# Two-layer gated linear attention and RWKV model with FFN and MoE

A Trainium2 kernel in Tile, and a series of changes to it. Each change is traced through the code, then its result is given.

The kernel runs a two-layer model over 256 tokens: `mixer` joins a gated linear attention path and an RWKV path, and `ffn` and `moe` supply the feed-forward parts. Most weights stream by DMA into tiles of tag "raw", `split` turns the projection weights into an F32R high and low part on ScalarE and VectorE, and TensorE accumulates three products per block into PSUM. In layer 0, `start` forms the first ten input products one contraction block at a time while the modulation is still being computed, and keeps the `win0` blocks in the slots of later mixer tiles. Order comes from semaphores generated from the tile accesses, and a tile takes its slot at its first write, once the earlier tile of that slot is released by all of its readers. Modulation groups come from a generator that `feed` advances and `need` drives until the required group is present.

## The inputs

The reference program's inputs, by name, type and shape:

~~~text
x: float32 [1, 256, 1024]
c: float32 [1, 1024]
w_ada: float32 [2, 1024, 6144]
b_ada: float32 [2, 6144]
ln1_g: float32 [2, 1024]
ln2_g: float32 [2, 1024]
w_in: float32 [2, 1024, 6928]
gla_alpha_up: float32 [2, 16, 512]
gla_alpha_b: float32 [2, 512]
gla_norm_g: float32 [2, 1024]
gla_w_o: float32 [2, 1024, 1024]
rwkv_mu: float32 [2, 1792]
rwkv_w0: float32 [2, 512]
rwkv_w2: float32 [2, 64, 512]
rwkv_a0: float32 [2, 512]
rwkv_a2: float32 [2, 64, 512]
rwkv_g2: float32 [2, 128, 512]
rwkv_k_k: float32 [2, 512]
rwkv_k_a: float32 [2, 512]
rwkv_r_k: float32 [2, 8, 64]
rwkv_lnx_g: float32 [2, 512]
rwkv_lnx_b: float32 [2, 512]
rwkv_w_o: float32 [2, 512, 1024]
w_out: float32 [2, 1024, 1024]
ffn_w1: float32 [1, 1024, 2816]
ffn_w3: float32 [1, 1024, 2816]
ffn_w2: float32 [1, 2816, 1024]
moe_router: float32 [1, 1024, 8]
moe_w1: float32 [1, 8, 1024, 3584]
moe_w3: float32 [1, 8, 1024, 3584]
moe_w2: float32 [1, 8, 3584, 1024]
lnf_g: float32 [1024]
~~~

## The kernel

This version passes the check below. Parts that the changes do not touch are left out, as marked.

~~~python
import math
from contextlib import ExitStack
import numpy as np
import concourse.bass as bass
import concourse.tile as tile
from concourse import mybir
F32 = mybir.dt.float32
F32R = mybir.dt.float32r
I32 = mybir.dt.int32
BF16 = mybir.dt.bfloat16
AF = mybir.ActivationFunctionType
ALU = mybir.AluOpType
AX = mybir.AxisListType
PSUM = bass.MemoryType.PSUM
P = 128
T = 256
D = 1024
KC = 8
L = 2
FFN = 2816
NF = FFN // P
MF = 3584
NJ = MF // 512
NE = 8
NPRE = 10
C_DECAY = 0.5 * math.exp(-0.5)
VEC = [("b_ada", 48), ("ln1", 8), ("ln2", 8), ("alpha_b", 4), ("norm_g", 8), ("mu", 14), ("w0", 4), ("a0", 4),
       ("k_k", 4), ("k_a", 4), ("r_k", 4), ("lnx_g", 4), ("lnx_b", 4)]
VOFF = {}
_o = 0
for _n, _w in VEC:
    VOFF[_n] = (_o, _o + _w)
    _o += _w
NVEC = _o
CST = [("ident", 128), ("one", 1), ("blk", 128), ("amask", 128), ("iota", 128), ("rev", 8), ("trilx", 128)]
COFF = {}
_o = 0
for _n, _w in CST:
    COFF[_n] = (_o, _o + _w)
    _o += _w
NCST = _o
NCST1 = COFF["trilx"][0]
GATE_SEQ = [("q", 0), ("k", 0), ("a", 0), ("a", 1), ("q", 1), ("k", 1), ("a", 2), ("a", 3), ("g", 0), ("g", 1),
            ("q", 2), ("k", 2), ("a", 4), ("a", 5), ("g", 2), ("g", 3), ("q", 3), ("k", 3), ("a", 6), ("a", 7),
            ("g", 4), ("g", 5), ("g", 6), ("g", 7)]
def constants():
    c = np.zeros((P, NCST), np.float32)
    def put(n, a):
        c[:a.shape[0], COFF[n][0]:COFF[n][0] + a.shape[1]] = a
    i = np.arange(P)
    put("ident", np.eye(P))
    put("one", np.ones((P, 1)))
    put("blk", (i[:, None] // 64 == i[None, :] // 64).astype(np.float32))
    s, t = i[:, None] % 64, i[None, :] % 64
    put("amask", np.where(i[None, :] < 64, s < t, s <= t).astype(np.float32))
    put("trilx", (i[:, None] < i[None, :]).astype(np.float32))
    put("iota", np.broadcast_to(i[None, :], (P, P)))
    put("rev", np.broadcast_to(8 - np.arange(8)[None, :], (P, 8)))
    gmask = ((s <= t) & (i[:, None] // 64 == i[None, :] // 64)).astype(np.int32)
    smask = np.broadcast_to((np.arange(T) % 64 != 0).astype(np.float32), (P, T))
    return c, np.ascontiguousarray(gmask), np.ascontiguousarray(smask)
def mtiles(w):
    k, m = w.shape[-2:]
    w = w.reshape(w.shape[:-2] + (k // P, P, m // P, P))
    n = w.ndim
    return np.transpose(w, tuple(range(n - 4)) + (n - 3, n - 2, n - 4, n - 1))
def cols(a):
    return np.swapaxes(a.reshape(a.shape[:-1] + (-1, P)), -1, -2)
def pack(inp):
    f = {k: np.asarray(v) for k, v in inp.items()}
    o = {}
    o["xT"] = np.ascontiguousarray(f["x"].reshape(T, KC, P).transpose(2, 1, 0))
    o["cT"] = np.ascontiguousarray(f["c"].reshape(KC, P).T)
    o["lnf"] = np.ascontiguousarray(f["lnf_g"].reshape(KC, P).T)
    mu = f["rwkv_mu"]
    r, wd, k, v, ad, gd = np.split(mu, np.cumsum([512, 64, 512, 512, 64]), axis=-1)
    mus = np.concatenate([r, k, v, wd, ad, gd], -1)
    parts = [f["b_ada"], f["ln1_g"], f["ln2_g"], f["gla_alpha_b"], f["gla_norm_g"], mus, f["rwkv_w0"], f["rwkv_a0"],
             f["rwkv_k_k"], f["rwkv_k_a"], f["rwkv_r_k"].reshape(L, 512), f["rwkv_lnx_g"], f["rwkv_lnx_b"]]
    o["vec"] = np.ascontiguousarray(np.concatenate([cols(a) for a in parts], -1))
    o["wada"] = f["w_ada"]
    w = f["w_in"]
    q, kk, vv, g, pa, r, wd, k2, v2, ad, gd, ga, gb = np.split(
        w, np.cumsum([512, 512, 1024, 1024, 16, 512, 64, 512, 512, 64, 128, 1024]), axis=-1)
    tl = {n: mtiles(a) for n, a in dict(q=q, k=kk, g=g, r=r, K=k2, V=v2, W=np.concatenate([wd, ad], -1), G=gd, a=ga,
                                        b=gb).items()}
    seq = [("W", 0), ("G", 0)]
    for i in range(4):
        seq += [("r", i), ("K", i), ("V", i)]
    seq += [(n, i) for n, i in GATE_SEQ] + [("b", i) for i in range(8)]
    t = np.stack([tl[n][:, :, i] for n, i in seq], 1)
    t = t.reshape(L, len(seq) // 2, 2, P, KC * P).transpose(0, 1, 3, 2, 4)
    o["win"] = np.ascontiguousarray(t).reshape(L, len(seq) // 2, P, 2048)
    o["win0"] = np.ascontiguousarray(t[0, :NPRE // 2].reshape(NPRE // 2, P, 2, KC, P).transpose(3, 1, 0, 2, 4)).reshape(
        KC, P, NPRE * P)
    a = f["w_ada"][0, :, :2 * D].reshape(2, 4, P, 2, 4, 2, P).transpose(4, 0, 2, 1, 3, 5, 6)
    o["wad0"] = np.ascontiguousarray(a).reshape(4, 2, P, 2048)
    vt = vv.reshape(L, 2, 4, P, 2, 512).transpose(0, 4, 1, 3, 2, 5)
    o["wv"] = np.ascontiguousarray(vt).reshape(L, 4, P, 2048)
    o["wpa"] = np.ascontiguousarray(pa.reshape(L, KC, P, 16).transpose(0, 2, 1, 3)).reshape(L, P, 128)
    o["wsm"] = np.ascontiguousarray(np.concatenate([np.concatenate([f["rwkv_w2"], f["rwkv_a2"]], 1), f["rwkv_g2"]], 2))
    o["alpha"] = f["gla_alpha_up"]
    def units(w, n):
        t = mtiles(w)
        l, _, m, k, _ = t.shape
        return np.ascontiguousarray(t.reshape(l, P, m // n, n, k * P).transpose(0, 2, 1, 3, 4)).reshape(
            l, m // n, P, n * k * P)
    o["wog"] = units(f["gla_w_o"], 2)
    o["wor"] = units(f["rwkv_w_o"], 4)
    o["wout"] = units(f["w_out"], 2)
    a, b = mtiles(f["ffn_w1"])[0], mtiles(f["ffn_w3"])[0]
    o["f13"] = np.ascontiguousarray(np.stack([a, b], 2).transpose(1, 0, 2, 3, 4)).reshape(NF, P, 2048)
    o["f2"] = np.ascontiguousarray(f["ffn_w2"][0].reshape(NF // 2, 2, P, D).transpose(0, 2, 1, 3)).reshape(
        NF // 2, P, 2048)
    o["router"] = np.ascontiguousarray(f["moe_router"][0].reshape(KC, P, NE).transpose(1, 0, 2)).reshape(P, KC * NE)
    m1, m3 = [f[n][0].reshape(NE, KC, P, NJ, 512).transpose(0, 3, 2, 1, 4).reshape(NE, NJ, 1, P, 4096)
              for n in ("moe_w1", "moe_w3")]
    m2 = f["moe_w2"][0].reshape(NE, NJ, 4, P, D).transpose(0, 1, 3, 2, 4).reshape(NE, NJ, 1, P, 4096)
    o["moe"] = np.concatenate([m1, m3, m2], 2)
    o["cst"], o["gmask"], o["smask"] = constants()
    return o
class K:
    def __init__(self, tc, A, ctx):
        self.tc, self.nc, self.A, self.ctx = tc, tc.nc, A, ctx
        self.cp = ctx.enter_context(tc.tile_pool(name="cp", bufs=1))
        self.ps = ctx.enter_context(tc.tile_pool(name="ps", bufs=1, space=PSUM))
        self.side = None
    def pj(self):
        return self.ps.tile([P, 512], F32, name="pj", bufs=3)
    def pc(self):
        return self.ps.tile([P, 512], F32, name="pc", bufs=2)
    def pg(self):
        return self.ps.tile([P, 512], F32, name="pg", bufs=2)
    def load_consts(self):
        nc, A, cp = self.nc, self.A, self.cp
        self.x = cp.tile([P, KC, T], F32, name="x")
        self.c = cp.tile([P, KC], F32, name="c")
        nc.sync.dma_start(self.c, A["cT"])
        nc.scalar.dma_start(self.x, A["xT"])
        self.vec = cp.tile([P, L, NVEC], F32, name="vec")
        nc.sync.dma_start(self.vec, A["vec"].rearrange("l p n -> p l n"))
        self.cst = cp.tile([P, NCST1], F32, name="cst")
        nc.scalar.dma_start(self.cst, A["cst"][:, :NCST1])
        self.bf = cp.tile([P, 2, P], BF16, name="bf")
        nc.gpsimd.memset(self.bf[:, 1], 1.0)
        self.router = cp.tile([P, KC * NE], F32, name="router")
        self.gmask = cp.tile([P, P], I32, name="gmask")
        self.smask = cp.tile([P, T], F32, name="smask")
        self.lnf = cp.tile([P, KC], F32, name="lnf")
        self.mod = [cp.tile([P, 48], F32, name=f"mod{l}") for l in range(L)]
        self.sbd = [cp.tile([P, 4, P], F32, name=f"sbd{i}") for i in range(2)]
        for s in self.sbd:
            nc.gpsimd.memset(s, 0.0)
        self.att = cp.tile([P, 2, P], F32, name="att0"), cp.tile([P, 2, P], F32, name="att1")
        for a in self.att:
            nc.gpsimd.memset(a, 0.0)
        self.c32 = cp.tile([P, KC, 32], F32, name="c32")
        sg = cp.tile([P, KC], F32, name="csg")
        nc.scalar.activation(sg, self.c, AF.Silu)
        nc.vector.tensor_copy(self.c32, sg[:, :, None].to_broadcast([P, KC, 32]))
    def load_late(self):
        nc, A = self.nc, self.A
        nc.scalar.dma_start(self.gmask, A["gmask"])
        nc.scalar.dma_start(self.smask, A["smask"])
        nc.scalar.dma_start(self.lnf, A["lnf"])
        nc.scalar.dma_start(self.router, A["router"])
        tri = self.cp.tile([P, P], F32, name="dg")
        nc.scalar.dma_start(tri, A["cst"][:, NCST1:])
        nc.vector.tensor_copy(self.bf[:, 0], tri)
    def k(self, n):
        a, b = COFF[n]
        return self.cst[:, a:b]
    def v(self, l, n, i=None):
        a, b = VOFF[n]
        if i is None:
            return self.vec[:, l, a:b]
        return self.vec[:, l, a + i:a + i + 1]
    def ada_units(self, l, g):
        nc = self.nc
        ps = self.ps.tile([P, 512], F32, name="ada")
# ... lines 181 to 190 left out
        rows = self.cp.tile([P, T], F32, name="arows")
        nc.scalar.activation(rows, ps[:, :T], AF.Copy)
        pt = self.ps.tile([P, 512], F32, name="ada")
# ... lines 194 to 202 left out
    def need(self, l, g):
        while self.have < l * 6 + g:
            self.feed()
    def feed(self, n=1):
        for _ in range(n):
            next(self.ada, None)
    def gain(self, l, which):
        self.need(l, 1 if which == 1 else 4)
        nc = self.nc
        A = self.cp.tile([P, KC], F32, name=f"gain{which}{l}")
        o = 8 if which == 1 else 32
        nc.vector.scalar_tensor_tensor(A, self.mod[l][:, o:o + 8], 1.0, self.v(l, f"ln{which}"), ALU.add, ALU.mult)
        sh = self.mod[l][:, 0:8] if which == 1 else self.mod[l][:, 24:32]
        return A, sh
    def stat_start(self):
        self.ss = self.pc()
    def stat(self, kc, pair=False, sq=None):
        nc = self.nc
        if sq is None:
            sq = self.cp.tile([P, T], F32, name="sq", bufs=2)
# ... lines 223 to 228 left out
        for tt in range(2):
            nc.tensor.matmul(self.ss[:, tt:tt + 1], sq[:, tt * P:(tt + 1) * P], self.k("one"),
                             start=kc < 2 - (not pair) and tt == 0, stop=kc == KC - 1, skip_group_check=True)
    def rsq(self, src, n, scale=None, eps=None, floor=None):
        nc = self.nc
        w = self.cp.tile([P, 3, 16], F32, name="rsq", bufs=2)
        m, y, t = [w[:, i, :n] for i in range(3)]
        if floor is None:
            nc.vector.tensor_scalar(m, src, scale, eps, ALU.mult, ALU.add)
        else:
            nc.vector.tensor_scalar(m, src, floor, None, ALU.max)
        nc.vector.tensor_scalar(y.bitcast(I32), m.bitcast(I32), -0.5, float(0x5f200000), ALU.mult, ALU.add)
        for a, b in RSQ:
            nc.vector.tensor_tensor(t, y, y, ALU.mult)
            nc.vector.scalar_tensor_tensor(t, t, b, m, ALU.mult, ALU.mult)
            nc.vector.scalar_tensor_tensor(y, t, a, y, ALU.add, ALU.mult)
        return y
    def spread(self, out, cols):
        n = len(cols[0])
        for tt in range(2):
            for i, c in enumerate(cols[tt]):
                s = slice(i * P // n, (i + 1) * P // n)
                self.nc.tensor.matmul(out[s, tt * P:(tt + 1) * P], c.to_broadcast([P, P // n]), self.k("ident"),
                                      start=True, stop=True)
    def rstd(self):
        y = self.rsq(self.ss[:, :2], 2, 1.0 / D, 1e-6)
        rs = self.pc()[:, :T]
        self.spread(rs, [[y[:, 0:1]], [y[:, 1:2]]])
        return rs
    def split(self, src):
        nc = self.nc
        w = src.shape[-1]
        hi = self.st.tile([P, 512], F32R, name="hi", bufs=SPLIT_BUFS)
        lo = self.st.tile([P, 512], F32R, name="lo", bufs=SPLIT_BUFS)
        nc.scalar.activation(hi[:, :w], src, AF.Copy)
        nc.vector.tensor_tensor(lo[:, :w], src, hi[:, :w].bitcast(F32), ALU.subtract)
        return hi, lo
    def raw(self, ap, side=False):
        if side and self.side:
            w = self.side.tile([P, 2048], F32, name="raw2", bufs=4)
        else:
            w = self.st.tile([P, 2048], F32, name="raw", bufs=RAW_BUFS)
        self.nc.sync.dma_start(w if len(ap.shape) == 2 else w.rearrange("p (a n) -> p a n", a=ap.shape[1]), ap)
        return w
    def project(self, w, act):
        nc = self.nc
        nk = w.shape[-1] // P
        o = self.pj()[:, :T]
        ah, al = act
        for g in range(0, nk, 4):
            hi, lo = self.split(w[:, g * P:(g + 4) * P])
            for i in range(4):
                kc = g + i
                s = slice(i * P, i * P + P)
                nc.tensor.matmul(o, hi[:, s], ah[:, kc, :], start=kc == 0, stop=False)
                nc.tensor.matmul(o, hi[:, s], al[:, kc, :], start=False, stop=False)
                nc.tensor.matmul(o, lo[:, s], ah[:, kc, :], start=False, stop=kc == nk - 1)
        return o
    def norm_split(self, kcs, gain, sh, rs, hh, hl, tmp):
        nc = self.nc
        for kc in kcs:
            t = tmp()
            nc.vector.scalar_tensor_tensor(t, self.x[:, kc, :], gain[:, kc:kc + 1], rs, ALU.mult, ALU.mult)
            nc.scalar.activation(hh[:, kc, :], t, AF.Identity, bias=sh[:, kc:kc + 1])
            nc.vector.scalar_tensor_tensor(hl[:, kc, :], t, sh[:, kc:kc + 1], hh[:, kc, :].bitcast(F32),
                                           ALU.add, ALU.subtract)
RSQ = ((1.68185903, -0.70388303), (1.5 + 4.755e-7, -0.5 - 1.585e-7))
RAW_BUFS = 3
SPLIT_BUFS = 5
R_BUFS = 6
G_BUFS = 9
MOE_BUFS = 10
def start(k, dp, hh, hl, tmp):
    nc, A = k.nc, k.A
    ps = k.rstd()
    rs = dp.tile([P, 512], F32, name="mis")[:, :T]
    nc.scalar.activation(rs, ps, AF.Copy)
    gain = k.cp.tile([P, KC], F32, name="gain10")
    ident, mod, b, ln = k.k("ident"), k.mod[0], k.v(0, "b_ada"), k.v(0, "ln1")
    slots = iter(("O", "UV", "BT", "TT", "AR", "ta", "BK", "vt"))
    acc = [k.pj() for _ in range(3)] + [k.pg() for _ in range(2)]
    wa, wi = {}, {}
    def load(a, i):
        if a == 0:
            w = dp.tile([P, 4096], F32, name="big")
            wa[a] = w[:, :2048], w[:, 2048:]
            for h in range(2):
                nc.sync.dma_start(wa[a][h], A["wad0"][a, h])
        elif a < 4:
            wa[a] = [k.raw(A["wad0"][a, h]) for h in range(2)]
        if i >= 0:
            for kc in (2 * i, 2 * i + 1):
                wi[kc] = dp.tile([P, 2048], F32, name=next(slots))[:, :NPRE * P]
                nc.sync.dma_start(wi[kc], A["win0"][kc])
    def scale(a):
        ps = k.ps.tile([P, 512], F32, name="ada")
        for h in range(2):
            for i in range(4):
                for j in range(4):
                    nc.tensor.matmul(ps[32 * j:32 * j + 32, :P], k.c32[:, 4 * h + i, :],
                                     wa[a][h][:, (4 * i + j) * P:(4 * i + j + 1) * P], start=h + i == 0,
                                     stop=h * i == 3)
        rows = k.cp.tile([P, T], F32, name="arows")[:, :P]
        nc.scalar.activation(rows, ps[:, :P], AF.Copy)
        pt = k.ps.tile([P, 512], F32, name="ada")
        nc.tensor.transpose(pt[:, :P], rows, ident)
        for g in (1, 0):
            s = slice(8 * g + 2 * a, 8 * g + 2 * a + 2)
            nc.vector.tensor_tensor(mod[:, s], pt[:, 64 * g:64 * g + 64:32], b[:, s], ALU.add)
        s = slice(2 * a, 2 * a + 2)
        nc.vector.scalar_tensor_tensor(gain[:, s], mod[:, 8 + 2 * a:10 + 2 * a], 1.0, ln[:, s], ALU.add, ALU.mult)
        k.norm_split((2 * a, 2 * a + 1), gain, mod[:, 0:8], rs, hh, hl, tmp)
    def products(kc):
        for g in range(0, NPRE, 4):
            hi, lo = k.split(wi[kc][:, g * P:min(g + 4, NPRE) * P])
            for m in range(g, min(g + 4, NPRE)):
                o = acc[m // 2][:, m % 2 * T:m % 2 * T + T]
                q = slice((m - g) * P, (m - g + 1) * P)
                nc.tensor.matmul(o, hi[:, q], hh[:, kc, :], start=kc == 0 and m % 2 == 0, stop=False,
                                 skip_group_check=True)
                nc.tensor.matmul(o, hi[:, q], hl[:, kc, :], start=False, stop=False, skip_group_check=True)
                nc.tensor.matmul(o, lo[:, q], hh[:, kc, :], start=False, stop=kc == KC - 1, skip_group_check=True)
    load(0, -1)
    scale(0)
    for a in range(4):
        load(a + 1, a)
        if a < 3:
            scale(a + 1)
        products(2 * a)
        products(2 * a + 1)
    return {m: acc[m // 2][:, m % 2 * T:m % 2 * T + T] for m in range(NPRE)}
def mixer(k, l):
    tc, nc, A = k.tc, k.nc, k.A
    ctx = ExitStack()
    dp = ctx.enter_context(tc.tile_pool(name=f"mix{l}", bufs=1, reuse_waits="tile"))
    def t1(w=T):
        return dp.tile([P, w], F32, name="t1" if w == T else f"t{w}", bufs=R_BUFS if w == T else 1)
    def g1(w=T):
        return dp.tile([P, w], F32, name="g1", bufs=G_BUFS)
    V = lambda n, i: k.v(l, n, i)
    ident, blk = k.k("ident"), k.k("blk")
    sm = dp.tile([P, 1024], F32, name="sm")
    al = dp.tile([16, 512], F32, name="al")
    wpa = dp.tile([P, P], F32, name="wpa")
    dv = dp.tile([P, 26], F32, name="dv")
    hh = dp.tile([P, KC, T], F32R, name="hh")
    hl = dp.tile([P, KC, T], F32R, name="hl")
    pre = {} if l else start(k, dp, hh, hl, t1)
    nc.sync.dma_start(sm, A["wsm"][l])
    nc.sync.dma_start(al, A["alpha"][l])
    nc.sync.dma_start(wpa, A["wpa"][l])
    if not l:
        k.load_late()
    omu, hw0, ha0, oka = dv[:, 0:14], dv[:, 14:18], dv[:, 18:22], dv[:, 22:26]
    nc.vector.tensor_scalar(omu, k.v(l, "mu"), -1.0, 1.0, ALU.mult, ALU.add)
    nc.vector.tensor_scalar(dv[:, 14:22], k.vec[:, l, VOFF["w0"][0]:VOFF["a0"][1]], 0.5, None, ALU.mult)
    nc.vector.tensor_scalar(oka, k.v(l, "k_a"), -1.0, 1.0, ALU.mult, ALU.add)
    sgd = dp.tile([P, T], F32, name="sgd")
    pas = dp.tile([16, T], F32, name="pas")
    PC = dp.tile([P, 4, 4], F32, name="PC")
    O = dp.tile([P, 8, T], F32, name="O")
    big = dp.tile([P, 4096], F32, name="big")
    ff = dp.tile([P, 4, T], F32, name="ff")
    UV = dp.tile([P, 4, 8, 64], F32, name="UV")
    bv = dp.tile([P, 4, T], F32, name="bv")
    mis = dp.tile([P, 512], F32, name="mis")
    BT = dp.tile([P, 4, 512], F32, name="BT")
    TT = dp.tile([P, 32, 64], F32, name="TT")
    TW = dp.tile([P, 32, 32], F32, name="TW")
    zt = dp.tile([P, 240], F32, name="zt")
    AR = dp.tile([P, 4, 4, 2, 64], F32, name="AR")
    if l:
        gain, sh = k.gain(l, 1)
        rs = k.rstd()
        k.norm_split(range(KC), gain, sh, rs, hh, hl, t1)
    ta = dp.tile([P, 8, T], F32, name="ta")
    BK = dp.tile([P, 4, 4, 2, 64], F32, name="BK")
    vt = dp.tile([P, 2, 1024], F32, name="vt")
    act = (hh, hl)
    W = {}
    def unit(u):
        if u not in W:
            W[u] = k.raw(A["win"][l, u])
        return W[u]
    def tile_of(i):
        w = unit(i // 2)
        return w[:, (i % 2) * 1024:(i % 2) * 1024 + 1024]
    def proj(i):
        return pre.pop(i) if i in pre else k.project(tile_of(i), act)
    def shift(ps, i):
        o = t1()
        nc.scalar.activation(o, ps, AF.Identity, scale=omu[:, i:i + 1])
        nc.vector.scalar_tensor_tensor(o[:, 1:], ps[:, :T - 1], V("mu", i), o[:, 1:], ALU.mult, ALU.add)
        return o
    wdad = shift(proj(0), 12)
    nc.scalar.activation(wdad[0:64], wdad[0:64], AF.Tanh)
    gds = shift(proj(1), 13)
    nc.scalar.activation(sgd, gds, AF.Tanh, scale=0.5)
    nc.vector.tensor_scalar(sgd, sgd, 0.5, 0.5, ALU.mult, ALU.add)
    hi, lo = k.split(wpa)
# ... lines 429 to 435 left out
    PP, IP, AI, KK = [big[:, i * 1024:(i + 1) * 1024].rearrange("p (h t) -> p h t", h=4) for i in range(4)]
    for hp in range(2):
# ... lines 438 to 445 left out
        for i in range(2):
            ht = 2 * hp + i
            d = t1()
            nc.scalar.activation(d, pw[:, i * T:(i + 1) * T], AF.Tanh, scale=0.5, bias=hw0[:, ht:ht + 1])
            nc.vector.tensor_scalar(d, d, 1.0, None, ALU.add)
            cum = t1()
            nc.vector.tensor_tensor_scan(cum, k.smask, d, 0.0, ALU.mult, ALU.add)
            nc.scalar.activation(PP[:, ht], cum, AF.Exp, scale=-C_DECAY)
            nc.scalar.activation(IP[:, ht], cum, AF.Exp, scale=C_DECAY)
            nc.vector.tensor_copy(PC[:, ht], PP[:, ht, 63:T:64])
            a = t1()
            nc.scalar.activation(a, pa_[:, i * T:(i + 1) * T], AF.Tanh, scale=0.5, bias=ha0[:, ht:ht + 1])
            nc.vector.tensor_scalar(a, a, 0.5, 0.5, ALU.mult, ALU.add)
            nc.vector.tensor_scalar(ff[:, ht], a, V("k_a", ht), oka[:, ht:ht + 1], ALU.mult, ALU.add)
            nc.vector.tensor_tensor(AI[:, ht], a, IP[:, ht], ALU.mult)
    ch = lambda a: a.rearrange("p (c t) -> p c t", c=4)
    def head_sums(ps, ht, sq):
        for tt in range(2):
            nc.tensor.matmul(ps[:, tt * 8 + 2 * ht:tt * 8 + 2 * ht + 2], sq[:, tt * P:(tt + 1) * P], blk[:, ::64],
                             start=ht == 0 and tt == 0, stop=ht == 3, skip_group_check=True)
    def head_cols(y, ht):
        return [[y[:, i:i + 1] for i in (tt * 8 + 2 * ht, tt * 8 + 2 * ht + 1)] for tt in range(2)]
    pss = k.pc()
    for ht in range(4):
        r = shift(proj(2 + 3 * ht), ht)
        nc.vector.tensor_tensor(AR[:, ht, :, 1, :], ch(r), ch(PP[:, ht]), ALU.mult)
        ks = shift(proj(3 + 3 * ht), 4 + ht)
        nc.scalar.activation(KK[:, ht], ks, AF.Identity, scale=V("k_k", ht))
        sq = t1()
        nc.scalar.activation(sq, KK[:, ht], AF.Square)
        head_sums(pss, ht, sq)
        k2 = t1()
        nc.vector.tensor_tensor(k2, ks, ff[:, ht], ALU.mult)
        nc.vector.tensor_tensor(BK[:, ht, :, 0, :], ch(k2), ch(IP[:, ht]), ALU.mult)
        rkr = t1()
        nc.vector.scalar_tensor_tensor(rkr, r, V("r_k", ht), k2, ALU.mult, ALU.mult)
        pb = k.pc()
        nc.tensor.matmul(pb[:, :T], blk, rkr, start=True, stop=True)
        vs = shift(proj(4 + 3 * ht), 8 + ht)
        nc.vector.tensor_tensor(bv[:, ht], vs, pb[:, :T], ALU.mult)
        nc.vector.tensor_scalar(bv[:, ht], bv[:, ht], V("lnx_b", ht), None, ALU.add)
# ... lines 487 to 501 left out
    AT = dp.tile([P, 32, P], F32, name="big")
# ... lines 503 to 515 left out
    Z = dp.tile([P, 32, 32], F32, name="ff")
# ... lines 517 to 546 left out
    Y = dp.tile([P, 4, T], F32, name="TW")
# ... lines 548 to 591 left out
    yhl = dp.tile([P, 8, T], F32R, name="AR")
# ... lines 593 to 612 left out
    def values(half):
        pv = [k.pj(), k.pj()]
        for g in range(2):
            w = k.raw(A["wv"][l, half * 2 + g])
            for b in range(4):
                kc = g * 4 + b
                hi, lo = k.split(w[:, b * 512:(b + 1) * 512])
                for tt in range(2):
                    q = slice(tt * P, tt * P + P)
                    nc.tensor.matmul(pv[tt], hh[:, kc, q], hi, start=kc == 0, stop=False)
                    nc.tensor.matmul(pv[tt], hl[:, kc, q], hi, start=False, stop=False)
                    nc.tensor.matmul(pv[tt], hh[:, kc, q], lo, start=False, stop=kc == KC - 1)
        for tt in range(2):
            nc.scalar.activation(vt[:, tt, half * 512:half * 512 + 512], pv[tt], AF.Copy)
    gss = dp.tile([P, 8], F32, name="gss")
    def decay(h):
# ... lines 629 to 633 left out
        nc.scalar.activation(e, zb, AF.Abs)
        nc.scalar.activation(e, e, AF.Exp, scale=-1.0)
        nc.scalar.activation(e, e, AF.Ln, bias=1.0)
        nc.vector.scalar_tensor_tensor(zb, zb, 0.0, e, ALU.min, ALU.subtract)
        b = g1()
        nc.vector.tensor_tensor_scan(b, k.smask, zb, 0.0, ALU.mult, ALU.add)
        eb, enb = g1(), g1()
        nc.scalar.activation(eb, b, AF.Exp, scale=1.0 / 16)
        nc.scalar.activation(enb, b, AF.Exp, scale=-1.0 / 16)
        return eb, enb
    def head(h, qp, eb):
        qe = g1()
        nc.vector.scalar_tensor_tensor(qe, qp, float(128 ** -0.5), eb, ALU.mult, ALU.mult)
        return qe
    def head2(h, kp, qe, eb, enb):
# ... lines 649 to 666 left out
        for par, i in ((0, 0), (1, 0), (0, 1)):
            s = slice(64 * par, 64 * par + 64)
            nc.tensor.matmul(pk[par][:, i * T:(i + 1) * T], kdt[s, i * P:(i + 1) * P], vt[s, i, h * T:h * T + T],
                             start=True, stop=True)
        Ss = [g1()]
        nc.scalar.activation(Ss[0], pk[0][:, :T], AF.Copy)
        for c, o in ((1, pk[1][:, :T]), (2, pk[0][:, T:])):
            S = g1()
# ... lines 675 to 677 left out
        for d in range(2):
            vs = slice(h * T + d * P, h * T + d * P + P)
            for p in range(2):
                nc.tensor.matmul(po[:, d * T + p * P:d * T + p * P + P], vt[:, p, vs], att[:, p, :],
                                 start=d == 0 and p == 0, stop=False, skip_group_check=True)
            for c in range(1, 4):
                nc.tensor.matmul(po[:, d * T + c * 64:d * T + c * 64 + 64], Ss[c - 1][:, d * P:(d + 1) * P],
# ... lines 685 to 688 left out
        for d in range(2):
            sq = g1()
            nc.scalar.activation(sq, po[:, d * T:(d + 1) * T], AF.Square)
            for tt in range(2):
                nc.tensor.matmul(pq[:, tt:tt + 1], sq[:, tt * P:(tt + 1) * P], k.k("one"),
                                 start=d == 0 and tt == 0, stop=d == 1, skip_group_check=True)
        nc.vector.tensor_copy(gss[:, 2 * h:2 * h + 2], pq[:, :2])
    def gate(i, pg):
        u = g1()
        nc.scalar.activation(u, pg, AF.Tanh, scale=0.5)
        nc.vector.scalar_tensor_tensor(u, u, 1.0, pg, ALU.add, ALU.mult)
        nc.vector.tensor_tensor(O[:, i], u, O[:, i], ALU.mult)
    values(0)
    ebs = {0: decay(0)}
    qes = {}
    for n, (kind, i) in enumerate(GATE_SEQ):
        if (kind, i) == ("q", 2):
            values(1)
        ps = k.project(tile_of(14 + n), act)
        if kind == "q":
            qes[i] = head(i, ps, ebs[i][0])
        elif kind == "k":
            head2(i, ps, qes[i], *ebs[i])
            if i < 3:
                ebs[i + 1] = decay(i + 1)
        elif kind == "a":
            nc.scalar.activation(ta[:, i], ps, AF.Tanh, scale=0.5)
        else:
            gate(i, ps)
        if n % 2 == 0:
            k.feed()
    oh = dp.tile([P, 8, T], F32R, name="BK")
    ol = dp.tile([P, 8, T], F32R, name="vt")
    gsr = k.rsq(gss, 8, 1.0 / 256, 1e-5)
    for h in range(4):
        pb = k.pg()
        k.spread(pb, [[gsr[:, 2 * h + tt:2 * h + tt + 1]] for tt in range(2)])
        for d in range(2):
            i = 2 * h + d
            u = g1()
            nc.vector.scalar_tensor_tensor(u, O[:, i], V("norm_g", i), pb[:, :T], ALU.mult, ALU.mult)
            nc.scalar.activation(oh[:, i], u, AF.Copy, scale=0.5)
            nc.vector.scalar_tensor_tensor(ol[:, i], u, 0.5, oh[:, i].bitcast(F32), ALU.mult, ALU.subtract)
    for i in range(8):
        if i % 2 == 0:
            w = k.raw(A["wog"][l, i // 2])
            if l:
                k.feed()
        py = k.project(w[:, (i % 2) * 1024:(i % 2) * 1024 + 1024], (oh, ol))
        nc.vector.scalar_tensor_tensor(ta[:, i], ta[:, i], 1.0, py, ALU.add, ALU.mult)
    mh = dp.tile([P, 8, T], F32R, name="BK")
    ml = dp.tile([P, 8, T], F32R, name="vt")
    for i in range(8):
        gb = k.project(tile_of(38 + i), act)
        tb = g1()
        nc.scalar.activation(tb, gb, AF.Tanh, scale=0.5)
        if i % 4 == 0:
            w = k.raw(A["wor"][l, i // 4])
        py = k.project(w[:, (i % 4) * 512:(i % 4) * 512 + 512], (yh, yl))
        nc.vector.scalar_tensor_tensor(tb, tb, 1.0, py, ALU.add, ALU.mult)
        nc.vector.tensor_tensor(tb, tb, ta[:, i], ALU.add)
        nc.scalar.activation(mh[:, i], tb, AF.Copy, scale=0.5)
        nc.vector.scalar_tensor_tensor(ml[:, i], tb, 0.5, mh[:, i].bitcast(F32), ALU.mult, ALU.subtract)
    for i in range(8):
        if i % 2 == 0:
            w = k.raw(A["wout"][l, i // 2])
            k.need(l, 2)
            if i == 0 and l:
                tail = early(k, l)
        po = k.project(w[:, (i % 2) * 1024:(i % 2) * 1024 + 1024], (mh, ml))
        nc.vector.scalar_tensor_tensor(k.x[:, i], po, k.mod[l][:, 16 + i:17 + i], k.x[:, i], ALU.mult, ALU.add)
        if i == 0:
# ... lines 761 to 765 left out
def ffn(k, l):
    tc, nc, A = k.tc, k.nc, k.A
    with tc.tile_pool(name="ffn", bufs=1, reuse_waits="tile") as dp:
        k.side = dp
        t1 = lambda: dp.tile([P, T], F32, name="t1", bufs=6)
        hh = dp.tile([P, KC, T], F32R, name="hh")
        hl = dp.tile([P, KC, T], F32R, name="hl")
        gain, sh = k.gain(l, 2)
        rs = k.rstd()
        k.norm_split(range(KC), gain, sh, rs, hh, hl, t1)
        acc = [k.pc(), k.pg(), k.pc(), k.pg()]
        pend = []
        def second(f, a, w2):
            ah, al = a
            for m in range(8):
                if m % 4 == 0:
                    hi, lo = k.split(w2[:, m * P:(m + 4) * P])
                o = acc[m // 2][:, (m % 2) * T:(m % 2) * T + T]
                s = slice((m % 4) * P, (m % 4) * P + P)
                nc.tensor.matmul(o, hi[:, s], ah, start=f == 0 and m % 2 == 0, stop=False, skip_group_check=True)
                nc.tensor.matmul(o, hi[:, s], al, start=False, stop=False, skip_group_check=True)
                nc.tensor.matmul(o, lo[:, s], ah, start=False, stop=f == NF - 1, skip_group_check=True)
        for f in range(NF):
            w = k.raw(A["f13"][f])
            if f % 2 == 0:
                w2 = k.raw(A["f2"][f // 2], True)
            p1 = k.project(w[:, :1024], (hh, hl))
            p3 = k.project(w[:, 1024:], (hh, hl))
            u = t1()
            nc.scalar.activation(u, p1, AF.Silu)
            nc.vector.tensor_tensor(u, u, p3, ALU.mult)
            ah = dp.tile([P, T], F32R, name="ah", bufs=3)
            al = dp.tile([P, T], F32R, name="al", bufs=3)
# ... lines 799 to 814 left out
def moe(k, l, out):
    tc, nc, A = k.tc, k.nc, k.A
    ctx = ExitStack()
    dp = ctx.enter_context(tc.tile_pool(name="moe", bufs=1, reuse_waits="tile"))
    sp = ctx.enter_context(tc.tile_pool(name="moew", bufs=1, reuse_waits="tile"))
    ident = k.k("ident")
    th = dp.tile([P, 2, D], F32R, name="th")
    tl = dp.tile([P, 2, D], F32R, name="tl")
# ... lines 823 to 834 left out
    def fetch():
        while todo and len(blocks) < MOE_BUFS:
            w = sp.tile([P, 2048], F32, name="raw", bufs=MOE_BUFS)
            e, j, b, h = todo[0]
            nc.sync.dma_start(w, A["moe"][e, j, b][:, h * 2048:(h + 1) * 2048])
            blocks.append((w, todo.pop(0)))
    fetch()
    y = k.rsq(k.ss[:, :2], 2, 1.0 / D, 1e-6)
    lg = dp.tile([P, 2, NE], F32, name="lg")
# ... lines 844 to 846 left out
    R = dp.tile([P, 16, 2, NE], F32, name="R")
    sc = dp.tile([P, 8, 2, 1], F32, name="sc")
# ... lines 849 to 863 left out
    mask = dp.tile([P, 2, NE], BF16, name="mask")
    nc.vector.tensor_tensor(mask, oh[0], oh[1], ALU.add)
    pp = k.ps.tile([P, 512], F32, name="ada")
# ... lines 867 to 875 left out
    cnt = dp.tile([P, 1], F32, name="cnt")
    nc.vector.tensor_reduce(cnt, pp[:, 2 * NE:3 * NE], AX.X, ALU.max)
    cnti = dp.tile([P, 1], I32, name="cnti")
    nc.vector.tensor_copy(cnti, cnt)
    for c in range(4):
        s = slice(c * T, c * T + T)
        for tt in range(2):
            h = dp.tile([P, 512], F32, name="u", bufs=3)[:, :T]
# ... lines 884 to 897 left out
    def experts(base):
        if base:
            io = dp.tile([P, P], F32, name="io")
# ... lines 901 to 903 left out
        def route(pair):
            Pm = dp.tile([P, 2, 2, P], F32R, name="Pm", bufs=2)
# ... lines 906 to 909 left out
            xh = dp.tile([P, KC, T], F32R, name="xh")
            xl = dp.tile([P, KC, T], F32R, name="xl")
# ... lines 912 to 920 left out
            gs = dp.tile([P, 2], F32, name="gs", bufs=2)
# ... lines 922 to 931 left out
            PT = dp.tile([P, 2, T], F32R, name="PT", bufs=2)
            nc.scalar.activation(PT.rearrange("p a b -> p (a b)"), pt, AF.Copy)
            return xh, xl, gs, PT
        def split(src):
            hi = sp.tile([P, 1024], F32R, name="hi", bufs=4)
            lo = sp.tile([P, 1024], F32R, name="lo", bufs=4)
            nc.scalar.activation(hi, src, AF.Copy)
            nc.vector.tensor_tensor(lo, src, hi.bitcast(F32), ALU.subtract)
            return hi, lo
# ... lines 941 to 944 left out
        def block(e, j, b):
            for h in range(2):
                fetch()
                w, at = blocks.pop(0)
                assert at == (e, j, b, h)
                for g in range(2):
                    yield split(w[:, g * 1024:(g + 1) * 1024])
        def down(e, j, py, ah, al):
            for z, (hi, lo) in enumerate(block(e, j, 2)):
                for n in range(2):
                    s = slice(n * 512, n * 512 + 512)
                    nc.tensor.matmul(py[n], ah[:, z], hi[:, s], start=j == 0 and z == 0, stop=False)
                    nc.tensor.matmul(py[n], al[:, z], hi[:, s], start=False, stop=False)
                    nc.tensor.matmul(py[n], ah[:, z], lo[:, s], start=False, stop=j == NJ - 1 and z == 3)
        def scatter(py, gate, PTe, last):
            if last:
                k.stat_start()
            yh = dp.tile([P, D], F32R, name="yh")
            yl = dp.tile([P, D], F32R, name="yl")
# ... lines 964 to 968 left out
            for m in range(0, KC, 2):
# ... lines 970 to 974 left out
                for z in range(2):
                    nc.vector.scalar_tensor_tensor(k.x[:, m + z], pd[:, z * T:(z + 1) * T],
                                                   k.mod[l][:, 40 + m + z:41 + m + z], k.x[:, m + z], ALU.mult, ALU.add)
                    if last:
                        k.stat(m + z, sq=dp.tile([P, 512], F32, name="u", bufs=3)[:, :T])
            if last:
                final(k, out, [dp.tile([P, 4, T], F32, name=n) for n in ("yh", "yl")])
        nxt = route(0)
        pend = None
        for e in range(NE):
# ... lines 985 to 988 left out
            for j in range(NJ):
# ... lines 990 to 1011 left out
                u = dp.tile([P, 512], F32, name="u", bufs=3)
# ... lines 1013 to 1017 left out
                ah = dp.tile([P, 4, P], F32R, name="ah", bufs=2)
                al = dp.tile([P, 4, P], F32R, name="al", bufs=2)
# ... lines 1020 to 1030 left out
def final(k, out, fo):
    nc = k.nc
    rs = k.rstd()
    for kc in range(KC):
        nc.vector.scalar_tensor_tensor(fo[kc // 4][:, kc % 4], k.x[:, kc], k.lnf[:, kc:kc + 1], rs, ALU.mult, ALU.mult)
        if kc % 2:
            nc.sync.dma_start(out[:, kc - 1:kc + 1], fo[kc // 4][:, kc % 4 - 1:kc % 4 + 1])
def early(k, l):
# ... lines 1039 to 1041 left out
    wg = k.cp.tile([P, KC, NE], F32, name="wg")
    k.lgs = k.cp.tile([P, NE], F32, name="lgs")
    k.sr = k.cp.tile([P, D], F32, name="sr")
# ... lines 1045 to 1058 left out
    k.lgx = k.ps.tile([P, 512], F32, name="ada")
    k.xT = [[k.pg(), k.pc()], [k.pg(), k.pj()]]
    def tile_(kc):
        dg = k.cp.tile([P, P], F32, name="dg")
        nc.vector.tensor_scalar(dg, k.k("ident"), gain[:, kc:kc + 1], None, ALU.mult)
        for tt in range(2):
            xk = k.x[:, kc, tt * P:(tt + 1) * P]
            nc.tensor.matmul(k.lgx[:, tt * NE:(tt + 1) * NE], xk, wg[:, kc], start=kc == 0 and tt == 0,
                             stop=kc == KC - 1, skip_group_check=True)
            nc.tensor.matmul(k.xT[tt][kc // 4][:, kc % 4 * P:(kc % 4 + 1) * P], xk, dg, start=True, stop=True)
    return tile_
def program(tc, A, dbg=None):
    ctx = ExitStack()
    with ctx:
        k = K(tc, A, ctx)
        nc = k.nc
        def dump(n):
            if dbg and n in dbg:
                nc.sync.dma_start(A[n], k.x)
            return dbg and dbg[-1] == n
        k.load_consts()
        with tc.tile_pool(name="st", bufs=1) as k.st:
# ... lines 1081 to 1097 left out
def kernel(**inputs):
# ... lines 1099 to 1102 left out
    A = {}
    for n, a in arrays.items():
        A[n] = nc.dram_tensor(n, a.shape, mybir.dt.from_np(a.dtype), kind="ExternalInput").ap()
    A["out"] = nc.dram_tensor("out", (P, KC, T), F32, kind="ExternalOutput").ap()
# ... lines 1107 to 1112 left out
~~~

## The check

Each version is built for the chip and then run in the instruction-level simulator with its race detector on. The run must end, and the outputs must be finite and agree with the reference within bounds. A version can fail by a data race (a PSUM bank conflict among them), a semaphore race, a deadlock, NaN or inf, wrong values, a read of memory that it has not written, or a refusal by the build. The simulator fills memory that was never written with NaN and refuses most reads of bytes that still belong to an earlier tile. Tile gives a tile its slot at its first write; tiles of one tag take their slots in the order in which the code first writes them, while other ready work may be reordered; a deadlock over slots is found when the kernel is built.

## Change 1, to the kernel above

~~~diff
--- before.py
+++ after.py
@@ -22,7 +22,6 @@
 MF = 3584
 NJ = MF // 512
 NE = 8
-NPRE = 10
 C_DECAY = 0.5 * math.exp(-0.5)
 VEC = [("b_ada", 48), ("ln1", 8), ("ln2", 8), ("alpha_b", 4), ("norm_g", 8), ("mu", 14), ("w0", 4), ("a0", 4),
        ("k_k", 4), ("k_a", 4), ("r_k", 4), ("lnx_g", 4), ("lnx_b", 4)]
@@ -43,6 +42,8 @@
 GATE_SEQ = [("q", 0), ("k", 0), ("a", 0), ("a", 1), ("q", 1), ("k", 1), ("a", 2), ("a", 3), ("g", 0), ("g", 1),
             ("q", 2), ("k", 2), ("a", 4), ("a", 5), ("g", 2), ("g", 3), ("q", 3), ("k", 3), ("a", 6), ("a", 7),
             ("g", 4), ("g", 5), ("g", 6), ("g", 7)]
+PRE = [0, 1] + [14 + n for n, (kind, _) in enumerate(GATE_SEQ) if kind == "a"]
+NPRE = len(PRE)
 def constants():
     c = np.zeros((P, NCST), np.float32)
     def put(n, a):
@@ -91,8 +92,8 @@
     t = np.stack([tl[n][:, :, i] for n, i in seq], 1)
     t = t.reshape(L, len(seq) // 2, 2, P, KC * P).transpose(0, 1, 3, 2, 4)
     o["win"] = np.ascontiguousarray(t).reshape(L, len(seq) // 2, P, 2048)
-    o["win0"] = np.ascontiguousarray(t[0, :NPRE // 2].reshape(NPRE // 2, P, 2, KC, P).transpose(3, 1, 0, 2, 4)).reshape(
-        KC, P, NPRE * P)
+    w0 = np.stack([tl[n][0, :, i] for n, i in [seq[j] for j in PRE]], 2)
+    o["win0"] = np.ascontiguousarray(w0.transpose(1, 0, 2, 3)).reshape(KC, P, NPRE * P)
     a = f["w_ada"][0, :, :2 * D].reshape(2, 4, P, 2, 4, 2, P).transpose(4, 0, 2, 1, 3, 5, 6)
     o["wad0"] = np.ascontiguousarray(a).reshape(4, 2, P, 2048)
     vt = vv.reshape(L, 2, 4, P, 2, 512).transpose(0, 4, 1, 3, 2, 5)
@@ -268,6 +269,8 @@
             w = self.side.tile([P, 2048], F32, name="raw2", bufs=4)
         else:
             w = self.st.tile([P, 2048], F32, name="raw", bufs=RAW_BUFS)
+        if len(ap.shape) == 2:
+            w = w[:, :ap.shape[1]]
         self.nc.sync.dma_start(w if len(ap.shape) == 2 else w.rearrange("p (a n) -> p a n", a=ap.shape[1]), ap)
         return w
     def project(self, w, act):
@@ -305,7 +308,7 @@
     nc.scalar.activation(rs, ps, AF.Copy)
     gain = k.cp.tile([P, KC], F32, name="gain10")
     ident, mod, b, ln = k.k("ident"), k.mod[0], k.v(0, "b_ada"), k.v(0, "ln1")
-    slots = iter(("O", "UV", "BT", "TT", "AR", "ta", "BK", "vt"))
+    slots = iter(("O", "UV", "BT", "TT", "AR", "BK", "vt"))
     acc = [k.pj() for _ in range(3)] + [k.pg() for _ in range(2)]
     wa, wi = {}, {}
     def load(a, i):
@@ -318,8 +321,11 @@
             wa[a] = [k.raw(A["wad0"][a, h]) for h in range(2)]
         if i >= 0:
             for kc in (2 * i, 2 * i + 1):
-                wi[kc] = dp.tile([P, 2048], F32, name=next(slots))[:, :NPRE * P]
-                nc.sync.dma_start(wi[kc], A["win0"][kc])
+                if kc < KC - 1:
+                    wi[kc] = dp.tile([P, 2048], F32, name=next(slots))[:, :NPRE * P]
+                    nc.sync.dma_start(wi[kc], A["win0"][kc])
+                else:
+                    wi[kc] = k.raw(A["win0"][kc])
     def scale(a):
         ps = k.ps.tile([P, 512], F32, name="ada")
         for h in range(2):
@@ -356,7 +362,7 @@
             scale(a + 1)
         products(2 * a)
         products(2 * a + 1)
-    return {m: acc[m // 2][:, m % 2 * T:m % 2 * T + T] for m in range(NPRE)}
+    return {i: acc[m // 2][:, m % 2 * T:m % 2 * T + T] for m, i in enumerate(PRE)}
 def mixer(k, l):
     tc, nc, A = k.tc, k.nc, k.A
     ctx = ExitStack()
@@ -405,6 +411,8 @@
     BK = dp.tile([P, 4, 4, 2, 64], F32, name="BK")
     vt = dp.tile([P, 2, 1024], F32, name="vt")
     act = (hh, hl)
+    for i in list(pre)[2:]:
+        nc.scalar.activation(ta[:, GATE_SEQ[i - 14][1]], pre.pop(i), AF.Tanh, scale=0.5)
     W = {}
     def unit(u):
         if u not in W:
@@ -704,7 +712,11 @@
     for n, (kind, i) in enumerate(GATE_SEQ):
         if (kind, i) == ("q", 2):
             values(1)
-        ps = k.project(tile_of(14 + n), act)
+        if n % 2 == 0:
+            k.feed()
+        if kind == "a" and not l:
+            continue
+        ps = proj(14 + n)
         if kind == "q":
             qes[i] = head(i, ps, ebs[i][0])
         elif kind == "k":
@@ -715,8 +727,6 @@
             nc.scalar.activation(ta[:, i], ps, AF.Tanh, scale=0.5)
         else:
             gate(i, ps)
-        if n % 2 == 0:
-            k.feed()
     oh = dp.tile([P, 8, T], F32R, name="BK")
     ol = dp.tile([P, 8, T], F32R, name="vt")
     gsr = k.rsq(gss, 8, 1.0 / 256, 1e-5)
~~~

The first layer's early products now cover tiles 0 and 1 and the eight "a" tiles, whose tanh fills `ta` early, and the last `win0` block loads through `k.raw`. Two things are to be checked: whether column block m of each `win0` row block is tile `PRE[m]`, and whether each slot taken by `ta` and the eighth block is released by its earlier tile without a deadlock.

`tl[n][0, :, i]` has axes (row, KC, column), and stacking on axis 2 gives (128, 8, 10, 128). The transpose (1, 0, 2, 3) and reshape leave tile `PRE[m]` in columns 128m to 128m + 127. `seq` places `GATE_SEQ[n]` at 14 + n, so `PRE` is 0, 1, 16, 17, 20, 21, 26, 27, 32, 33. `products` puts block m in half m % 2 of `acc[m // 2]`, and `start` returns it under `PRE[m]`; key 16 goes to `ta[:, 0]` and key 33 to `ta[:, 7]`.

`slots` omits "ta", so no earlier block of this pool holds that tag's slot when the early tanh first writes it. Block 7 is the seventh "raw" tile of `start`. With three slots it needs one of the fourth to sixth released, and the fourth, `wa[2][1]`, is read last in `scale(2)`, which stands before that load and waits for nothing after it.

The tanh lines read `acc[1]` to `acc[4]`, and `proj(0)` and `proj(1)` hand out `acc[0]`, so the PSUM slots come free too.

Verdict: it passes the check.

Result: the version passed the check.

## Change 2, on top of change 1

~~~diff
--- before.py
+++ after.py
@@ -362,7 +362,7 @@
             scale(a + 1)
         products(2 * a)
         products(2 * a + 1)
-    return {i: acc[m // 2][:, m % 2 * T:m % 2 * T + T] for m, i in enumerate(PRE)}
+    return {m: acc[m // 2][:, m % 2 * T:m % 2 * T + T] for m in range(NPRE)}
 def mixer(k, l):
     tc, nc, A = k.tc, k.nc, k.A
     ctx = ExitStack()
~~~

The dictionary that `start` returns is keyed by the accumulator's position m instead of by the tile index in `PRE`. Two things are to be checked: whether `GATE_SEQ[i - 14][1]` gives, for each key after the first two, the "a" index whose product that accumulator holds, and whether all eight slices of `ta` are written in layer 0 before the `wog` loop reads them.

The keys are now 0 to 9, and `list(pre)[2:]` is 2 to 9. `GATE_SEQ` has 24 entries, so `GATE_SEQ[i - 14]` takes negative indices: -12 to -5, which are entries 12 to 19. These are a4, a5, g2, g3, q3, k3, a6 and a7. The accumulators at positions 2 to 9 hold a0 to a7 in order, so a0 is put in slice 4 and a1 in slice 5, while a3, a4 and a5 all go to slice 3.

The slices written are therefore 4, 5, 2, 3, 3, 3, 6 and 7. Slices 0 and 1 receive nothing from this loop, and in layer 0 the gate loop executes `continue` at every "a" entry before its own tanh.

The `wog` loop begins at i = 0 and uses `ta[:, 0]` as an input. `slots` does not name "ta", so no weight block lies there: the slice was never written and the read is of unwritten memory. The misplaced slices are a second fault, but slice 0 is read first.

Verdict: it reads memory that it has not written, or goes out of bounds.

Result: the version read memory that it had not written, or went out of bounds.

~~~text
RuntimeError: Attempt to read data for sbuf tensor ta_740 (id: 130) accessed memory that's uninitialized
~~~

## Change 3, on top of change 1

~~~diff
--- before.py
+++ after.py
@@ -93,7 +93,7 @@
     t = t.reshape(L, len(seq) // 2, 2, P, KC * P).transpose(0, 1, 3, 2, 4)
     o["win"] = np.ascontiguousarray(t).reshape(L, len(seq) // 2, P, 2048)
     w0 = np.stack([tl[n][0, :, i] for n, i in [seq[j] for j in PRE]], 2)
-    o["win0"] = np.ascontiguousarray(w0.transpose(1, 0, 2, 3)).reshape(KC, P, NPRE * P)
+    o["win0"] = np.ascontiguousarray(w0.reshape(P, KC, P, NPRE).transpose(1, 0, 3, 2)).reshape(KC, P, NPRE * P)
     a = f["w_ada"][0, :, :2 * D].reshape(2, 4, P, 2, 4, 2, P).transpose(4, 0, 2, 1, 3, 5, 6)
     o["wad0"] = np.ascontiguousarray(a).reshape(4, 2, P, 2048)
     vt = vv.reshape(L, 2, 4, P, 2, 512).transpose(0, 4, 1, 3, 2, 5)
@@ -712,8 +712,6 @@
     for n, (kind, i) in enumerate(GATE_SEQ):
         if (kind, i) == ("q", 2):
             values(1)
-        if n % 2 == 0:
-            k.feed()
         if kind == "a" and not l:
             continue
         ps = proj(14 + n)
@@ -727,6 +725,8 @@
             nc.scalar.activation(ta[:, i], ps, AF.Tanh, scale=0.5)
         else:
             gate(i, ps)
+        if n % 2 == 0:
+            k.feed()
     oh = dp.tile([P, 8, T], F32R, name="BK")
     ol = dp.tile([P, 8, T], F32R, name="vt")
     gsr = k.rsq(gss, 8, 1.0 / 256, 1e-5)
~~~

The host packs `win0` through a reshape to `(P, KC, P, NPRE)` and a different transpose, and `k.feed()` returns to the end of the gate loop's body. Two things are to be checked: whether each `P`-column block that `products` slices from `wi[kc]` is the weight block of one tile in `PRE`, and whether `k.need` still obtains every modulation group after the steps that `continue` cuts short.

`w0` is a stack on axis 2 of arrays (row, KC, column), so its shape is (128, 8, 10, 128): for each row and kc, 1280 numbers with index 128m + column. `w0.reshape(P, KC, P, NPRE)` cuts the same run as 128 by 10 without moving anything. After the transpose (1, 0, 3, 2), column c of block m is run index 10c + m.

For block 0, columns 0 to 12 are columns 0, 10, ..., 120 of tile 0, and column 13 is index 130, column 2 of tile 1. Every 128-column block thus mixes all ten tiles. `products` slices `hi[:, q]` by these blocks, so the sums returned under 0 and 1 are not the W and G projections, and those under the other keys are not "a" projections. `shift(proj(0), 12)`, `shift(proj(1), 13)` and the early tanh carry finite but wrong numbers on.

The feed below `continue` is missed at n = 2, 6, 12 and 18 in layer 0. `need` repeats `self.feed()` while `self.have < l * 6 + g`, so its callers still get their groups.

Verdict: it gives wrong values.

Result: the version gave wrong values.

~~~text
output 0 (1, 256, 1024): relative error 1.304e+00 (under 2e-2 is asked for); farthest at (0, 253, 148): 99.20087432861328 for -161.54986572265625
~~~

## Change 4, on top of change 1

~~~diff
--- before.py
+++ after.py
@@ -93,7 +93,7 @@
     t = t.reshape(L, len(seq) // 2, 2, P, KC * P).transpose(0, 1, 3, 2, 4)
     o["win"] = np.ascontiguousarray(t).reshape(L, len(seq) // 2, P, 2048)
     w0 = np.stack([tl[n][0, :, i] for n, i in [seq[j] for j in PRE]], 2)
-    o["win0"] = np.ascontiguousarray(w0.transpose(1, 0, 2, 3)).reshape(KC, P, NPRE * P)
+    o["win0"] = np.ascontiguousarray(w0.reshape(P, KC, P, NPRE).transpose(1, 0, 3, 2)).reshape(KC, P, NPRE * P)
     a = f["w_ada"][0, :, :2 * D].reshape(2, 4, P, 2, 4, 2, P).transpose(4, 0, 2, 1, 3, 5, 6)
     o["wad0"] = np.ascontiguousarray(a).reshape(4, 2, P, 2048)
     vt = vv.reshape(L, 2, 4, P, 2, 512).transpose(0, 4, 1, 3, 2, 5)
@@ -308,7 +308,7 @@
     nc.scalar.activation(rs, ps, AF.Copy)
     gain = k.cp.tile([P, KC], F32, name="gain10")
     ident, mod, b, ln = k.k("ident"), k.mod[0], k.v(0, "b_ada"), k.v(0, "ln1")
-    slots = iter(("O", "UV", "BT", "TT", "AR", "BK", "vt"))
+    slots = iter(("O", "UV", "BT", "TT", "AR", "ta", "BK", "vt"))
     acc = [k.pj() for _ in range(3)] + [k.pg() for _ in range(2)]
     wa, wi = {}, {}
     def load(a, i):
@@ -712,8 +712,6 @@
     for n, (kind, i) in enumerate(GATE_SEQ):
         if (kind, i) == ("q", 2):
             values(1)
-        if n % 2 == 0:
-            k.feed()
         if kind == "a" and not l:
             continue
         ps = proj(14 + n)
@@ -727,6 +725,8 @@
             nc.scalar.activation(ta[:, i], ps, AF.Tanh, scale=0.5)
         else:
             gate(i, ps)
+        if n % 2 == 0:
+            k.feed()
     oh = dp.tile([P, 8, T], F32R, name="BK")
     ol = dp.tile([P, 8, T], F32R, name="vt")
     gsr = k.rsq(gss, 8, 1.0 / 256, 1e-5)
~~~

The host packs `win0` through a reshape to `(P, KC, P, NPRE)`, "ta" rejoins the `slots` list, and `k.feed()` returns to the end of the gate loop's body. Two things are to be checked: whether the axes of `w0` match that reshape, so that `products` multiplies the tiles named in `PRE`, and whether the `wi` block in slot "ta" is fully read before the early tanh writes `ta`.

Each stacked array is (row, KC, column) and the stack axis is 2, so the axes of `w0` are row, KC, tile, column, with sizes 128, 8, 10, 128. The reshape to `(P, KC, P, NPRE)` names the last two as column and tile, but only reinterprets the run of 1280. Column c of block m becomes run index 10c + m.

Take block 2, returned under key 16 for a0. Its columns 0 to 12 are columns 2, 12, ..., 122 of tile 0, and its column 13 is index 132, column 4 of tile 1. The early tanh puts that product in `ta[:, 0]`, and in layer 0 the `continue` keeps it there. Blocks 0 and 1 are mixed likewise, so `wdad` and `gds` are wrong too.

The sixth block, `wi[5]`, lies in slot "ta". `products(5)` reads it in three `split` calls, each a ScalarE copy and a VectorE subtraction. The new `ta` takes the slot only when all six have released it, so that place holds; the output is finite and wrong.

Verdict: it gives wrong values.

Result: the version gave wrong values.

~~~text
output 0 (1, 256, 1024): relative error 1.304e+00 (under 2e-2 is asked for); farthest at (0, 253, 148): 99.20087432861328 for -161.55015563964844
~~~

## Change 5, to the kernel above

~~~diff
--- before.py
+++ after.py
@@ -22,7 +22,6 @@
 MF = 3584
 NJ = MF // 512
 NE = 8
-NPRE = 10
 C_DECAY = 0.5 * math.exp(-0.5)
 VEC = [("b_ada", 48), ("ln1", 8), ("ln2", 8), ("alpha_b", 4), ("norm_g", 8), ("mu", 14), ("w0", 4), ("a0", 4),
        ("k_k", 4), ("k_a", 4), ("r_k", 4), ("lnx_g", 4), ("lnx_b", 4)]
@@ -43,6 +42,8 @@
 GATE_SEQ = [("q", 0), ("k", 0), ("a", 0), ("a", 1), ("q", 1), ("k", 1), ("a", 2), ("a", 3), ("g", 0), ("g", 1),
             ("q", 2), ("k", 2), ("a", 4), ("a", 5), ("g", 2), ("g", 3), ("q", 3), ("k", 3), ("a", 6), ("a", 7),
             ("g", 4), ("g", 5), ("g", 6), ("g", 7)]
+PRE = [0, 1] + [14 + n for n, (kind, _) in enumerate(GATE_SEQ) if kind == "a"]
+NPRE = len(PRE)
 def constants():
     c = np.zeros((P, NCST), np.float32)
     def put(n, a):
@@ -91,8 +92,8 @@
     t = np.stack([tl[n][:, :, i] for n, i in seq], 1)
     t = t.reshape(L, len(seq) // 2, 2, P, KC * P).transpose(0, 1, 3, 2, 4)
     o["win"] = np.ascontiguousarray(t).reshape(L, len(seq) // 2, P, 2048)
-    o["win0"] = np.ascontiguousarray(t[0, :NPRE // 2].reshape(NPRE // 2, P, 2, KC, P).transpose(3, 1, 0, 2, 4)).reshape(
-        KC, P, NPRE * P)
+    w0 = np.stack([tl[n][0, :, i] for n, i in [seq[j] for j in PRE]], 2)
+    o["win0"] = np.ascontiguousarray(w0.reshape(P, KC, P, NPRE).transpose(1, 0, 3, 2)).reshape(KC, P, NPRE * P)
     a = f["w_ada"][0, :, :2 * D].reshape(2, 4, P, 2, 4, 2, P).transpose(4, 0, 2, 1, 3, 5, 6)
     o["wad0"] = np.ascontiguousarray(a).reshape(4, 2, P, 2048)
     vt = vv.reshape(L, 2, 4, P, 2, 512).transpose(0, 4, 1, 3, 2, 5)
@@ -356,7 +357,7 @@
             scale(a + 1)
         products(2 * a)
         products(2 * a + 1)
-    return {m: acc[m // 2][:, m % 2 * T:m % 2 * T + T] for m in range(NPRE)}
+    return {i: acc[m // 2][:, m % 2 * T:m % 2 * T + T] for m, i in enumerate(PRE)}
 def mixer(k, l):
     tc, nc, A = k.tc, k.nc, k.A
     ctx = ExitStack()
@@ -405,6 +406,8 @@
     BK = dp.tile([P, 4, 4, 2, 64], F32, name="BK")
     vt = dp.tile([P, 2, 1024], F32, name="vt")
     act = (hh, hl)
+    for i in list(pre)[2:]:
+        nc.scalar.activation(ta[:, GATE_SEQ[i - 14][1]], pre.pop(i), AF.Tanh, scale=0.5)
     W = {}
     def unit(u):
         if u not in W:
~~~

The first layer's early products switch to the tiles in `PRE`, with `win0` packed through a new reshape and an early tanh into `ta`, while the gate loop still projects every entry. Two things are to be checked: whether `win0` gives `products` each tile's weights in the `P`-column blocks it slices, and whether `ta` holds the right tanh values after its early and later writes in layer 0.

`w0` has axes row, KC, tile, column, sizes 128, 8, 10, 128. Reading its 1280-number run as `(P, NPRE)` and swapping those axes puts run index 10c + m in column c of block m. Block 1 should be tile G: its columns 0 to 12 are columns 1, 11, ..., 121 of tile W, and column 13, index 131, is column 3 of G. No block that `products` slices holds one tile.

The early tanh writes such products into all eight slices of `ta`. The gate loop then calls `k.project(tile_of(14 + n), act)` for each "a" entry in layer 0 too, from `win`, and its tanh overwrites `ta[:, i]` before the `wog` loop reads it. So `ta` ends with the right values.

Keys 0 and 1 have no second writer. `proj(0)` and `proj(1)` pop the mixed sums, and `wdad = shift(proj(0), 12)` and `gds = shift(proj(1), 13)` take them in. The decay and gate inputs of the RWKV path in layer 0 are then wrong, while all bytes are written.

Verdict: it gives wrong values.

Result: the version gave wrong values.

~~~text
output 0 (1, 256, 1024): relative error 1.194e+00 (under 2e-2 is asked for); farthest at (0, 253, 148): 154.17662048339844 for -161.55015563964844
~~~

## Change 6, on top of change 1

~~~diff
--- before.py
+++ after.py
@@ -712,11 +712,7 @@
     for n, (kind, i) in enumerate(GATE_SEQ):
         if (kind, i) == ("q", 2):
             values(1)
-        if n % 2 == 0:
-            k.feed()
-        if kind == "a" and not l:
-            continue
-        ps = proj(14 + n)
+        ps = k.project(tile_of(14 + n), act)
         if kind == "q":
             qes[i] = head(i, ps, ebs[i][0])
         elif kind == "k":
@@ -727,6 +723,8 @@
             nc.scalar.activation(ta[:, i], ps, AF.Tanh, scale=0.5)
         else:
             gate(i, ps)
+        if n % 2 == 0:
+            k.feed()
     oh = dp.tile([P, 8, T], F32R, name="BK")
     ol = dp.tile([P, 8, T], F32R, name="vt")
     gsr = k.rsq(gss, 8, 1.0 / 256, 1e-5)
~~~

The gate loop again projects every entry with `k.project`, the first layer's "a" entries included, and `k.feed()` runs at the end of each even step. Two things are to be checked: whether the second tanh write to `ta[:, i]` in layer 0 leaves the value that the `wog` loop needs, and whether the additional `raw` and `pj` tiles of those projections obtain their slots without a deadlock.

The early loop writes `ta[:, GATE_SEQ[i - 14][1]]` with tanh of half the product of tile i with `hh` and `hl`. At an "a" step the gate loop forms `k.project(tile_of(14 + n), act)`, where `act` is the same pair and `tile_of` takes the same tile from `win`, and applies the same tanh. Entry 2 writes a0 again, entry 19 writes a7 again. Both writes are ScalarE activations of the same slice, tracked as write after write, and the `wog` loop reads after the second; both add the same products in the same order of contraction blocks.

An "a" pair is one unit: tiles 16 and 17 are unit 8, 20 and 21 unit 10, 26 and 27 unit 13, 32 and 33 unit 16. Each unit takes one of three "raw" slots and its last reader is the `split` of the next step. Each projection takes one of three "pj" slots, and its reader is the tanh that follows at once, into a `ta` that already holds its slot. Neither release waits for a later tile of its tag, so no circle forms.

Verdict: it passes the check.

Result: the version passed the check.

## Change 7, on top of change 1

~~~diff
--- before.py
+++ after.py
@@ -308,7 +308,7 @@
     nc.scalar.activation(rs, ps, AF.Copy)
     gain = k.cp.tile([P, KC], F32, name="gain10")
     ident, mod, b, ln = k.k("ident"), k.mod[0], k.v(0, "b_ada"), k.v(0, "ln1")
-    slots = iter(("O", "UV", "BT", "TT", "AR", "BK", "vt"))
+    slots = iter(("O", "UV", "BT", "TT", "AR", "ta", "BK", "vt"))
     acc = [k.pj() for _ in range(3)] + [k.pg() for _ in range(2)]
     wa, wi = {}, {}
     def load(a, i):
~~~

The list `slots` in `start` has "ta" again between "AR" and "BK", so `win0` blocks 5 and 6 load into slots "ta" and "BK". Two things are to be checked: whether `products(5)` has finished reading the block in slot "ta" before the early tanh writes `ta`, and whether the seven blocks taken from `slots` and the one from `k.raw` all obtain slots without a deadlock.

`next(slots)` is called for kc = 0 to 6, so the sixth name, "ta", goes to `wi[5]`. `products(5)` reads that block in three `split` calls, at g = 0, 4 and 8, each with a ScalarE copy into `hi` and a VectorE subtraction into `lo`. The mixer's `ta` is another tile of the tag with one slot, and its first write is the early tanh. That write waits for the release, which depends on all six readers. None of them needs `ta`, so the tanh comes after and overwrites only dead weights.

The seven names used are O, UV, BT, TT, AR, ta and BK. Each block is the first tile of its tag in the pool, with 2048 floats per partition, so each slot is free at the DMA. The mixer tiles of these names are written later, and for their slots they wait only for the reads in `products`. "vt" stays unused by `start`.

Block 7 is the seventh "raw" tile there. With three slots it needs the fourth, `wa[2][1]`, released by `scale(2)`, which precedes that load. The wait ends.

Verdict: it passes the check.

Result: the version passed the check.

## Change 8, on top of change 1

~~~diff
--- before.py
+++ after.py
@@ -92,8 +92,8 @@
     t = np.stack([tl[n][:, :, i] for n, i in seq], 1)
     t = t.reshape(L, len(seq) // 2, 2, P, KC * P).transpose(0, 1, 3, 2, 4)
     o["win"] = np.ascontiguousarray(t).reshape(L, len(seq) // 2, P, 2048)
-    w0 = np.stack([tl[n][0, :, i] for n, i in [seq[j] for j in PRE]], 2)
-    o["win0"] = np.ascontiguousarray(w0.transpose(1, 0, 2, 3)).reshape(KC, P, NPRE * P)
+    o["win0"] = np.ascontiguousarray(t[0, :NPRE // 2].reshape(NPRE // 2, P, 2, KC, P).transpose(3, 1, 0, 2, 4)).reshape(
+        KC, P, NPRE * P)
     a = f["w_ada"][0, :, :2 * D].reshape(2, 4, P, 2, 4, 2, P).transpose(4, 0, 2, 1, 3, 5, 6)
     o["wad0"] = np.ascontiguousarray(a).reshape(4, 2, P, 2048)
     vt = vv.reshape(L, 2, 4, P, 2, 512).transpose(0, 4, 1, 3, 2, 5)
~~~

The host packs `win0` from the first `NPRE // 2` units of `t` in `seq` order, where it stacked the tiles listed in `PRE`. Two things are to be checked: whether column block m of `win0` is the weight tile that `start` returns under key `PRE[m]`, and whether the early tanh fills `ta` with the products of the eight "a" tiles.

`t` holds the tiles in `seq` order, two per unit. `t[0, :NPRE // 2]` is units 0 to 4, and the transpose (3, 1, 0, 2, 4) gives KC, row, unit, half, column, so column block m is tile `seq[m]`: W0, G0, r0, K0, V0, r1, K1, V1, r2, K2. `start` still returns the sum of block m under `PRE[m]`, which is 0, 1, 16, 17, 20, 21, 26, 27, 32, 33. Only the first two agree; key 16 names a0 and carries r0, key 33 names a7 and carries K2.

The early loop takes keys 16 to 33 and writes tanh of half of r0, K0, V0, r1, K1, V1, r2 and K2 into `ta[:, 0]` to `ta[:, 7]`. In layer 0 the gate loop executes `continue` at every "a" entry, so these values remain. The `wog` loop multiplies each `py` by `ta[:, i]` plus 1.0, which gates that path with the wrong projections.

Tiles 2 to 13 are not keys of `pre`, so `proj` computes them from `win` correctly. Every byte is written and finite; the gate alone is wrong.

Verdict: it gives wrong values.

Result: the version gave wrong values.

~~~text
output 0 (1, 256, 1024): relative error 1.090e+00 (under 2e-2 is asked for); farthest at (0, 197, 664): -109.65503692626953 for 147.0299835205078
~~~
